# A change to a kernel

A Trainium2 kernel in raw Bass. Each change is traced through the code before it is run; then its result is given, and at the end why.

## The inputs

From the reference program:

~~~python
D_MODEL = 1024
BATCH = 1
SEQ = 1024
DEPTH = 1
CHUNK = 64
BLOCK = 128
N_META = 16
FRONT = BLOCK
META_START = FRONT - N_META
N_MIXERS = 3
SB_DIM = 128
SB_HEADS = D_MODEL // SB_DIM
DIFF_DIM = 128
DIFF_HEADS = D_MODEL // (2 * DIFF_DIM)
SWA_DIM = 64
SWA_Q_HEADS = D_MODEL // SWA_DIM
SWA_KV_HEADS = SWA_Q_HEADS // 8
SWA_GROUP = SWA_Q_HEADS // SWA_KV_HEADS
WINDOW = 128
WINDOW_CHUNKS = WINDOW // CHUNK
D_FF = 2816
ROPE_THETA = 10000.0
RMS_EPS = 1e-5
NEG = -1e30
HI = lax.Precision.HIGHEST
kernel_name = "hybrid_stickbreak_diff_swa_macaron"
_drawn_inputs = setup_inputs
def setup_inputs(seed: int = 0) -> dict:
    key = jax.random.key(seed)
    ks = jax.random.split(key, 19)
    n_sb = len(range(0, DEPTH, N_MIXERS))
    n_diff = len(range(1, DEPTH, N_MIXERS))
    n_swa = len(range(2, DEPTH, N_MIXERS))
    def normal(k, shape, scale):
        return scale * jax.random.normal(k, shape, jnp.float32)
    def gain(k, shape):
        return 1.0 + 0.02 * jax.random.normal(k, shape, jnp.float32)
    swa_cols = (SWA_Q_HEADS + 2 * SWA_KV_HEADS) * SWA_DIM
    return {
        "x": normal(ks[0], (BATCH, SEQ, D_MODEL), 1.0),
        "meta_tokens": normal(ks[1], (N_META, D_MODEL), 1.0),
        "ffn1_norm": gain(ks[2], (DEPTH, D_MODEL)),
        "ffn1_w_in": normal(ks[3], (DEPTH, D_MODEL, 2 * D_FF), D_MODEL ** -0.5),
        "ffn1_w_out": normal(ks[4], (DEPTH, D_FF, D_MODEL), D_FF ** -0.5),
        "mix_norm": gain(ks[5], (DEPTH, D_MODEL)),
        "ffn2_norm": gain(ks[6], (DEPTH, D_MODEL)),
        "ffn2_w_in": normal(ks[7], (DEPTH, D_MODEL, 2 * D_FF), D_MODEL ** -0.5),
        "ffn2_w_out": normal(ks[8], (DEPTH, D_FF, D_MODEL), D_FF ** -0.5),
        "sb_w_qkv": normal(ks[9], (n_sb, D_MODEL, 3 * SB_HEADS * SB_DIM), D_MODEL ** -0.5),
        "sb_w_o": normal(ks[10], (n_sb, SB_HEADS * SB_DIM, D_MODEL), D_MODEL ** -0.5),
        "diff_w_qkv": normal(ks[11], (n_diff, D_MODEL, 3 * DIFF_HEADS * 2 * DIFF_DIM), D_MODEL ** -0.5),
        "diff_lambda": normal(ks[12], (n_diff, 4, DIFF_DIM), 0.1),
        "diff_subln": gain(ks[13], (n_diff, 2 * DIFF_DIM)),
        "diff_w_o": normal(ks[14], (n_diff, DIFF_HEADS * 2 * DIFF_DIM, D_MODEL), D_MODEL ** -0.5),
        "swa_w_qkv": normal(ks[15], (n_swa, D_MODEL, swa_cols), D_MODEL ** -0.5),
        "swa_sinks": normal(ks[16], (n_swa, SWA_Q_HEADS), 0.5),
        "swa_w_o": normal(ks[17], (n_swa, SWA_Q_HEADS * SWA_DIM, D_MODEL), D_MODEL ** -0.5),
        "final_norm": gain(ks[18], (D_MODEL,)),
    }
def setup_inputs(seed=0):
    import zlib
    import numpy as np
    out = dict(_drawn_inputs(seed))
    spreads = {}
    factors = {'meta_tokens': 3.045,
     'ffn1_norm': 6.193,
     'mix_norm': 4.176,
     'ffn2_norm': 8.0,
     'final_norm': 2.901}
    for name, (base, spread) in spreads.items():
        noise = np.random.default_rng([zlib.crc32(name.encode()), seed]).standard_normal(out[name].shape)
        drawn = base * np.exp(spread * noise) if base else spread * noise
        out[name] = __import__('jax').numpy.asarray(drawn.astype(out[name].dtype))
    for name, factor in factors.items():
        out[name] = (out[name] * factor).astype(out[name].dtype)
    return out
~~~

## The kernel

This version passes the check below. Parts that the changes do not touch are left out, as marked.

~~~python
from contextlib import ExitStack
import concourse.bass as bass
from concourse import mybir
F32 = mybir.dt.float32
F32R = mybir.dt.float32r
ALU = mybir.AluOpType
ACT = mybir.ActivationFunctionType
P = 128
BANK = 512
FRAMES, META, D_MODEL = 1024, 16, 1024
TOKENS = FRAMES + META
KT = D_MODEL // P
D_FF = 2816
FF_PAIRS = D_FF // (2 * P)
FF_TILES = D_FF // P
HK = KT // 2
HEADS = 8
EPS = 1e-5
Q_SCALE = float(P) ** -0.5
NEG = -1e30
ALL_CHUNKS = [(0, 348), (348, 348), (696, 344)]
FRAME_CHUNKS = [(0, BANK), (BANK, BANK)]
HALF = (TOKENS // 2, FRAMES // 2)
UNIT_CHUNKS = (2, 1)
PRODUCTS = 7
LAST = PRODUCTS * (FF_TILES - 1)
TARGETS = "abcdadc"
SLOT_OF = (0, 1, 2, 3, 4, 5, 3)
UNIT_BANKS = ({"a": 0, "b": 6, "c": 2, "d": 4}, {"a": 0, "b": 1, "c": 2, "d": 5})
INPUT_OF = (0, 4, 1, 2, 5, 6, 3)
MADE = (1, 3, 5, 4, 6, 7, 8)
MAKES = 8
BY_DVE = (1, 3)
BUFFERS = 10
def input_los(m):
    by_dve = sum(i % PRODUCTS in BY_DVE for i in range(m))
    return by_dve, m - by_dve
META_TILE = FRAMES // P
X_TILES = [range(0, 5), range(5, META_TILE + 1)]
def attention_steps():
    steps = []
    for chunk in (1, 0):
        q_begin, q_end = chunk * BANK, (chunk + 1) * BANK
        for tile in range(q_end // P - 1, -1, -1):
            first = min(max(tile * P, q_begin), q_end - 2 * P)
            mask = None if tile * P < q_begin else P - (tile * P - first)
            steps.append((chunk, tile, first, q_end - first, mask))
        steps.append((chunk, META_TILE, q_begin, BANK, None))
    return steps
STEPS = attention_steps()
S = len(STEPS)
COMPLETIONS = sum(tile != META_TILE for _, tile, _, _, _ in STEPS)
LAST_OF_CHUNK = {chunk: max(t for t in range(S) if STEPS[t][0] == chunk) for chunk in (0, 1)}
SLOTS = S + 4
G_Q1, G_VT, G_K, G_O = 0, 1, 4, 7
K_ORDER = (2, 1, 0)
O_GROUPS, V_GROUPS = 16, 3
LAST_O_ORDER = [*range(KT, 2 * KT), *range(KT)]
LAST_O_BANKS = (6, 7, 0, 1)
LAST_O_SPLITS = (LAST_OF_CHUNK[1] + 2, S + 1)
LAST_O_AHEAD = 3
Q1_BANK, VT_BANKS, K_BANKS, V_BANKS = 7, (0, 1, 2), (6, 7, 3), (6, 7, 6)
FIRST_V_BANKS = (6, 7, 5)
Q0_BANK, O_BANK = 6, 7
VT_GROUPS = [(0, 4), (4, 8), (8, 9)]
V_FIRST_SLOT = KT + 1
V_SLOT = V_FIRST_SLOT + KT
OLD_GROUPS = V_GROUPS + G_O + V_GROUPS
GROUPS = G_O + O_GROUPS + V_GROUPS
def first_v_group(first):
    return G_O if first else G_O + O_GROUPS
def group_base(h):
    return V_GROUPS if isinstance(h, int) and h == 0 else GROUPS * h - (GROUPS - OLD_GROUPS)
GROUPS_BEFORE_LAST_O = GROUPS * HEADS - (GROUPS - OLD_GROUPS) - V_GROUPS
def completions_before(t):
    return sum(STEPS[s][1] != META_TILE for s in range(t))
def pool_splits(c, kt):
    return kt % 2 == 1
def wait(engine, semaphore, value):
    if isinstance(value, int) and value <= 0:
        return
    engine.wait_ge(semaphore, value)
def build(nc, x, meta, gains_in, w1_in, w1_out, w2_in, w2_out, w_qkv, w_o, g_final, out):
    ctx = ExitStack()
    with ctx:
        def sbuf(name, shape, dtype):
            return ctx.enter_context(nc.sbuf_tensor(name, shape, dtype))
        def sem(name):
            return ctx.enter_context(nc.semaphore(name))
        h = sbuf("h", [P, KT, TOKENS], F32)
        arena = sbuf("arena", [P, 35360], F32R)
        scratch = sbuf("scratch", [P, 8320], F32)
# ... lines 93 to 101 left out
        psum = ctx.enter_context(nc.psum_tensor("psum", [P, 8, BANK], F32))
        hidden_dram = nc.dram_tensor("hidden", (FF_TILES * P, TOKENS), F32).ap()
        def piece(arena, at, *dims):
            size = 1
            for n in dims:
                size *= n
            flat = arena[:, at:at + size]
            if len(dims) == 2:
                return flat.rearrange("p (a b) -> p a b", a=dims[0])
            if len(dims) == 3:
                return flat.rearrange("p (a b c) -> p a b c", a=dims[0], b=dims[1])
            if len(dims) == 4:
                return flat.rearrange("p (a b c d) -> p a b c d", a=dims[0], b=dims[1], c=dims[2])
            return flat
        def banks(n, at):
            if UNIT_CHUNKS[n] == 1:
                return psum[:, at, 0:HALF[n]]
            return psum[:, at:at + 2, 0:HALF[n] // 2]
        def flat(n, ap):
            return ap if UNIT_CHUNKS[n] == 1 else ap.rearrange("p (c w) -> p c w", c=UNIT_CHUNKS[n])
        def target(n, name):
            return banks(n, UNIT_BANKS[n][name])
        u_hi = piece(arena, 0, KT, TOKENS)
        u_lo = piece(arena, KT * TOKENS, KT, TOKENS)
        work = arena[:, 2 * KT * TOKENS:]
        x_tiles = piece(scratch, 0, 4, D_MODEL)
        sq_half = [piece(scratch, 4096, 3, HALF[n]) for n in range(2)]
        parts = [piece(scratch, 3072, BUFFERS, HALF[n]) for n in range(2)]
        sq = piece(scratch, 4096, 3, BANK)
        rstd = piece(scratch, 5632, 2, BANK)
        un = piece(scratch, 6656, 3, BANK)
        raw_gu = piece(scratch, 0, 2, KT, P)
        a11, a12 = raw_gu[:, 0, 0:HK], raw_gu[:, 0, HK:KT]
        a21, a22 = raw_gu[:, 1, 0:HK], raw_gu[:, 1, HK:KT]
        s3 = piece(scratch, 2048, HK, P)
        s2 = piece(scratch, 2560, HK, P)
        xy, c22, g0, g1, u0 = (scratch[:, 3072 + 520 * j:3072 + 520 * (j + 1)] for j in range(5))
        raw_d = piece(scratch, 0, 2, D_MODEL)
        raw_h = piece(scratch, 5672, 2, TOKENS)
        stage_a = piece(scratch, 0, 2, D_MODEL)
        zs = piece(scratch, 2048, 4, BANK)
        sp = piece(scratch, 4096, 3, BANK)
        wf = piece(scratch, 5632, 2, BANK)
# ... lines 145 to 149 left out
        def region(j):
            at = 6 * 1024 + (PRODUCTS - 1 - j) * 4160
            return arena[:, at:at + 4160]
        def inputs(n, j):
            return region(j)[:, 0:2 * HK * HALF[n]].rearrange("p (a k t) -> p a k t", a=2, k=HK)
# ... lines 155 to 167 left out
        w_lo = piece(work, 17696, 2, BANK)
# ... lines 169 to 214 left out
        CONSTANTS = 8
        NORM_BANKS = ((2, 4), (0, 1, 2), (3, 4))
        def ffn_over(engine, n):
            chunks = len(ALL_CHUNKS) if n == 0 else len(FRAME_CHUNKS)
            engine.wait_ge(ffns[n]["added"], FF_PAIRS * chunks * KT)
        def split_through(engine, m):
            by_pool = sum(pool_splits(i // KT, i % KT) for i in range(m + 1))
            wait(engine, norms[1]["lo"], m + 1 - by_pool)
            wait(engine, norms[1]["lo_pool"], by_pool)
        def norm_over(engine):
            split_through(engine, KT * len(ALL_CHUNKS) - 1)
        def inputs_made(engine, n, m):
            by_dve, by_pool = input_los(m)
            wait(engine, norms[2 * n]["lo"], by_dve)
            wait(engine, norms[2 * n]["lo_pool"], by_pool)
# ... lines 230 to 232 left out
            def load_x(t):
                rows = META if t == META_TILE else P
                src = meta[:, :] if t == META_TILE else x[t * P:(t + 1) * P, :]
                if t >= 4:
                    sp_eng.wait_ge(x_transposed, t - 3)
                sp_eng.dma_start(x_tiles[0:rows, t % 4, :], src).then_inc(x_loaded[t % 4], 16)
            def load_weights(n, u):
                s, w_in = ffns[n], (w1_in, w2_in)[n]
                gate = w_in[:, bass.ds(u * P, P)].rearrange("(k p) f -> p k f", p=P)
                up = w_in[:, bass.ds((u + FF_TILES) * P, P)].rearrange("(k p) f -> p k f", p=P)
                if not isinstance(u, int):
                    sp_eng.wait_ge(s["mixed"], 4 * u)
                sp_eng.dma_start(raw_gu[:, 0], gate).then_inc(s["w_loaded"], 16)
                if not isinstance(u, int):
                    sp_eng.wait_ge(s["w_lo"], PRODUCTS * u - 2)
                sp_eng.dma_start(raw_gu[:, 1], up).then_inc(s["w_loaded"], 16)
            def store_hidden(n, u):
                s, half = ffns[n], HALF[n]
                rows = hidden_dram[bass.ds(u * P, P), :]
                sp_eng.wait_ge(s["hid0"], u + 1)
                sp_eng.dma_start(rows[:, 0:half], u0[:, 0:half]).then_inc(s["hid_stored"], 16)
                sp_eng.wait_ge(s["hid1"], u + 1)
                sp_eng.dma_start(rows[:, half:2 * half], c22[:, 0:half]).then_inc(s["hid_stored"], 16)
            def load_down(n, i):
                s, w_out = ffns[n], (w1_out, w2_out)[n]
                down = w_out[bass.ds(i * (2 * P), 2 * P), :].rearrange("(t p) d -> p t d", p=P)
                sp_eng.dma_start(raw_d, down).then_inc(s["d_loaded"], 16)
            def load_hidden(n, i):
                s = ffns[n]
                rows = hidden_dram[bass.ds(i * (2 * P), 2 * P), 0:2 * HALF[n]].rearrange("(t p) d -> p t d", p=P)
                sp_eng.dma_start(raw_h[:, :, 0:2 * HALF[n]], rows).then_inc(s["h_loaded"], 16)
# ... lines 264 to 287 left out
            def load_a(unit, kind, head):
                slot = unit[0] % 2
                if kind == 3:
                    src = w_o[bass.ds(head * P, P), :]
                else:
                    src = w_qkv[:, bass.ds((head + kind * HEADS) * P, P)].rearrange("(k p) f -> p k f", p=P)
                dst = stage_a[:, slot, :]
                if kind != 3:
                    dst = dst.rearrange("p (k f) -> p k f", k=KT)
                wait(sp_eng, a_split, unit[0] - 1 + 4 * unit[1])
                sp_eng.dma_start(dst, src).then_inc(a_loaded[slot], 16)
# ... lines 299 to 319 left out
        def _(pool):
            nc.gpsimd.memset(ident[:], 0.0).then_inc(const_set, 1)
            nc.gpsimd.memset(ones[:], 1.0).then_inc(const_set, 1)
            nc.gpsimd.memset(h[:, 0, 0:3 * P], 0.0).then_inc(const_set, 1)
            pool.wait_ge(const_set, 3)
            nc.gpsimd.affine_select(out=ident[:], in_=ident[:], compare_op=ALU.not_equal, fill=1.0, base=0,
# ... lines 326 to 332 left out
            pool.wait_ge(const_set, 4)
            nc.gpsimd.tensor_copy(ident_r[:], ident[:]).then_inc(const_set, 1)
            def norm_lo(c):
                s, (at, cols) = norms[1], ALL_CHUNKS[c]
                for kt in range(KT):
                    if pool_splits(c, kt):
                        m = c * KT + kt
                        pool.wait_ge(s["hi"], m + 1)
                        nc.gpsimd.tensor_tensor(u_lo[:, kt, at:at + cols], un[:, m % 3, 0:cols],
                                                u_hi[:, kt, at:at + cols].bitcast(F32), ALU.subtract)\
                            .then_inc(s["lo_pool"], 1)
            def ffn(n):
                s, half = ffns[n], HALF[n]
                sources = (a11, s2, a21, s3, a12, a22, s2)
                def weight_lo(v, count):
                    slot = ring[:, SLOT_OF[v]]
                    pool.wait_ge(s["w_hi"], count)
                    nc.gpsimd.tensor_tensor(slot[:, 1], sources[v], slot[:, 0].bitcast(F32), ALU.subtract)\
                        .then_inc(s["w_lo"], 1)
                def mix(out, in0, in1, op):
                    nc.gpsimd.tensor_tensor(out, in0, in1, op).then_inc(s["mixed"], 1)
                def down_lo(i, j):
                    pool.wait_ge(s["d_hi"], i + 1)
                    nc.gpsimd.tensor_tensor(wd[j][:, 1], raw_d, wd[j][:, 0].bitcast(F32), ALU.subtract)\
                        .then_inc(s["d_lo"], 1)
                def hidden_lo(i, j):
                    pool.wait_ge(s["h_hi"], i + 1)
                    nc.gpsimd.tensor_tensor(hid[j][1][:, :, 0:2 * half], raw_h[:, :, 0:2 * half],
                                            hid[j][0][:, :, 0:2 * half].bitcast(F32), ALU.subtract)\
                        .then_inc(s["h_lo"], 1)
                if n == 1:
                    pool.wait_ge(w_done, S * HEADS)
                pool.wait_ge(s["w_loaded"], 32)
                mix(s3, a11, a21, ALU.subtract)
                pool.wait_ge(s["mixed"], 1)
                mix(a21, a21, a22, ALU.add)
                pool.wait_ge(s["mixed"], 2)
                mix(s2, a21, a11, ALU.subtract)
                weight_lo(0, 1)
                weight_lo(1, 2)
                weight_lo(2, 3)
                weight_lo(4, 4)
                pool.wait_ge(s["w_lo"], 4)
                mix(s2, a12, s2, ALU.subtract)
                weight_lo(5, 5)
                for p in range(HK):
                    for e in range(PRODUCTS):
                        if e in BY_DVE:
                            continue
                        m = PRODUCTS * p + e
                        v = inputs(n, INPUT_OF.index(e))
                        pool.wait_ge(norms[2 * n]["hi"], m + 1)
                        nc.gpsimd.tensor_tensor(v[:, 1, p], parts[n][:, m % BUFFERS], v[:, 0, p].bitcast(F32),
                                                ALU.subtract).then_inc(norms[2 * n]["lo_pool"], 1)
                with pool.Fori(0, FF_TILES - 1) as u:
                    for at, v in enumerate((3, 0, 6, 1, 2, 4, 5)):
                        weight_lo(v, PRODUCTS * u + 6 + at)
                weight_lo(3, LAST + 6)
                down_lo(0, 0)
                weight_lo(6, LAST + 7)
                hidden_lo(0, 0)
                with pool.Fori(0, FF_PAIRS // 2) as i:
                    for j in (1, 0):
                        down_lo(2 * i + 2 - j, j)
                        hidden_lo(2 * i + 2 - j, j)
            ffn(0)
            def split_weights(unit, kind):
                dst = (wq, w_kv, w_kv, wo)[kind]
                src = stage_a[:, unit[0] % 2, :]
                if kind != 3:
                    src = src.rearrange("p (k f) -> p k f", k=KT)
                pool.wait_ge(a_hi, unit[0] + 1 + 4 * unit[1])
                nc.gpsimd.tensor_tensor(dst[:, 1], src, dst[:, 0].bitcast(F32), ALU.subtract)\
                    .then_inc(a_split, 1)
            def split_last(half):
                pool.wait_ge(a_hi, 4 * HEADS + half)
                nc.gpsimd.tensor_tensor(wo_last[half][:, 1], stage_a[:, 1, half * BANK:(half + 1) * BANK],
                                        wo_last[half][:, 0].bitcast(F32), ALU.subtract).then_inc(a_split, 1)
# ... lines 411 to 444 left out
        def _(act):
            def take_high(c):
                for t in X_TILES[c]:
                    cols = META if t == META_TILE else P
                    act.wait_ge(x_transposed, t + 1)
                    src = psum[:, 6 * (t % 2) + 1, :].rearrange("p (k c) -> p k c", k=4)[:, :, 0:cols]
                    nc.scalar.activation(h[:, 4:8, t * P:t * P + cols], src, ACT.Copy).then_inc(h_high, 1)
                act.wait_ge(h_high, X_TILES[c][-1] + 1)
                act.wait_ge(h_low, X_TILES[c][-1] + 1)
            def norm(chunks, tile_ready, meanwhile):
                s = norms[1]
                def square(c, kt):
                    m, (at, cols) = c * KT + kt, chunks[c]
                    wait(act, s["summed"], m - 2)
                    nc.scalar.activation(sq[:, m % 3, 0:cols], h[:, kt, at:at + cols], ACT.Square)\
                        .then_inc(s["squared"], 1)
                def root(c):
                    cols = chunks[c][1]
                    act.wait_ge(s["summed"], KT * (c + 1))
                    if c >= 2:
                        act.wait_ge(s["un"], KT * (c - 1))
                    nc.scalar.activation(rstd[:, c % 2, 0:cols], psum[:, NORM_BANKS[1][c], 0:cols], ACT.Sqrt,
                                         scale=1.0 / D_MODEL, bias=eps[:, 0:1]).then_inc(s["root"], 1)
                def hi(c, kt):
                    m, (at, cols) = c * KT + kt, chunks[c]
                    act.wait_ge(s["un"], m + 1)
                    nc.scalar.activation(u_hi[:, kt, at:at + cols], un[:, m % 3, 0:cols], ACT.Copy)\
                        .then_inc(s["hi"], 1)
                nc.scalar.preload_act_table(ACT.Sqrt)
                ahead = len(chunks) - 1
# ... lines 475 to 492 left out
            def norm_halves(n, tile_ready, meanwhile):
                s, half = norms[2 * n], HALF[n]
                def square(c, kt):
                    m = c * KT + kt
                    wait(act, s["summed"], m - 2)
                    nc.scalar.activation(sq_half[n][:, m % 3], h[:, kt, c * half:(c + 1) * half], ACT.Square)\
                        .then_inc(s["squared"], 1)
                def root(c):
                    act.wait_ge(s["summed"], KT * (c + 1))
                    sums = banks(n, NORM_BANKS[2 * n][c])
                    nc.scalar.activation(sums, sums, ACT.Sqrt, scale=1.0 / D_MODEL, bias=eps[:, 0:1])\
                        .then_inc(s["root"], 1)
                nc.scalar.preload_act_table(ACT.Sqrt)
                for c in range(2):
                    for kt in range(KT):
                        tile_ready(c, kt)
                        square(c, kt)
                    if c == 0 and n == 1:
                        meanwhile()
                    root(c)
                if n == 0:
                    meanwhile()
                for p in range(HK):
                    for e in range(PRODUCTS):
                        m = PRODUCTS * p + e
                        v = inputs(n, INPUT_OF.index(e))
                        act.wait_ge(s["un"], MAKES * p + MADE[e])
                        nc.scalar.activation(v[:, 0, p], parts[n][:, m % BUFFERS], ACT.Copy).then_inc(s["hi"], 1)
            def weight_hi(n, v):
                source = (a11, s2, a21, s3, a12, a22, s2)[v]
                nc.scalar.activation(ring[:, SLOT_OF[v], 0], source, ACT.Copy).then_inc(ffns[n]["w_hi"], 1)
            def first_weights(n):
                def split():
                    s = ffns[n]
                    if n == 1:
                        act.wait_ge(q0_grouped, HEADS)
                    act.wait_ge(s["w_loaded"], 32)
                    weight_hi(n, 0)
                    act.wait_ge(s["mixed"], 3)
                    for v in (1, 2, 4, 5):
                        weight_hi(n, v)
                return split
            def ffn(n):
                s, half = ffns[n], HALF[n]
                def product_over(u, v):
                    act.wait_ge(s["used"], PRODUCTS * u + v + 1)
                def copy_x(u):
                    product_over(u, 0)
                    wait(act, s["c12"], u)
                    nc.scalar.activation(flat(n, xy[:, 0:half]), target(n, "a"), ACT.Copy).then_inc(s["x_copied"], 1)
                def silu_first(u):
                    product_over(u, 4)
                    nc.scalar.activation(flat(n, g0[:, 0:half]), target(n, "a"), ACT.Silu).then_inc(s["silu0"], 1)
                def silu_second(u):
                    act.wait_ge(s["c12"], u + 1)
                    nc.scalar.activation(g1[:, 0:half], g1[:, 0:half], ACT.Silu).then_inc(s["silu1"], 1)
                def down_hi(i, j):
                    act.wait_ge(s["d_loaded"], 16 * i + 16)
                    nc.scalar.activation(wd[j][:, 0], raw_d, ACT.Copy).then_inc(s["d_hi"], 1)
                def hidden_hi(i, j):
                    act.wait_ge(s["h_loaded"], 16 * i + 16)
                    nc.scalar.activation(hid[j][0][:, :, 0:2 * half], raw_h[:, :, 0:2 * half], ACT.Copy)\
                        .then_inc(s["h_hi"], 1)
                def unit(u, first, last):
                    if not first:
                        act.wait_ge(s["used"], PRODUCTS * u)
                    weight_hi(n, 3)
                    copy_x(u)
                    if not last:
                        act.wait_ge(s["w_loaded"], 32 * u + 64)
                        weight_hi(n, 0)
                    else:
                        down_hi(0, 0)
                    act.wait_ge(s["mixed"], 4 * u + 4)
                    product_over(u, 3)
                    weight_hi(n, 6)
                    if last:
                        hidden_hi(0, 0)
                    silu_first(u)
                    if not last:
                        act.wait_ge(s["mixed"], 4 * u + 7)
                        for v in (1, 2, 4, 5):
                            product_over(u, v)
                            weight_hi(n, v)
                    silu_second(u)
# ... lines 578 to 596 left out
            def split_weights(unit, kind):
                dst = (wq, w_kv, w_kv, wo)[kind]
                src = stage_a[:, unit[0] % 2, :]
                if kind != 3:
                    src = src.rearrange("p (k f) -> p k f", k=KT)
                act.wait_ge(a_loaded[unit[0] % 2], 16 * (unit[0] // 2 + 1) + 32 * unit[1])
                nc.scalar.activation(dst[:, 0], src, ACT.Copy).then_inc(a_hi, 1)
            def split_last(half):
                act.wait_ge(a_loaded[1], 16 * 2 + 32 * (HEADS - 1))
                nc.scalar.activation(wo_last[half][:, 0], stage_a[:, 1, half * BANK:(half + 1) * BANK], ACT.Copy)\
                    .then_inc(a_hi, 1)
            def head(hd, first, last):
                base = group_base(hd)
                def group_ready(g):
                    act.wait_ge(grouped, base + g + 1)
# ... lines 612 to 626 left out
                for s in range(SLOTS):
# ... lines 628 to 657 left out
                    for chunk, slot in ((1, LAST_OF_CHUNK[1] + 5), (0, SLOTS - 1)):
                        if s == slot:
                            act.wait_ge(weighed, S * hd + LAST_OF_CHUNK[chunk] + 1)
                            nc.scalar.activation(o[:, 0, chunk * BANK:(chunk + 1) * BANK], psum[:, 4 + chunk, :],
                                                 ACT.Copy).then_inc(o_hi_done, 1)
                if not first:
                    group_ready(G_O + O_GROUPS - 1)
                if not last:
                    split_weights((5, hd), 3)
            def split_first_weights():
                split_weights((0, 0), 2)
                split_weights((1, 0), 0)
            def h_ready(c, kt):
                act.wait_ge(ffns[0]["added"], KT * (len(ALL_CHUNKS) * (FF_PAIRS - 1) + c) + kt + 1)
            norm(ALL_CHUNKS, h_ready, split_first_weights)
            nc.scalar.preload_act_table_set("natural_log_exp_and_others")
# ... lines 674 to 677 left out
            def h_ready_2(c, kt):
                act.wait_ge(evacuated, GROUPS_BEFORE_LAST_O + KT * c + kt + 1)
# ... lines 680 to 682 left out
            for t in range(FRAMES // P):
                for half in range(2):
                    m = 2 * t + half
                    act.wait_ge(out_transposed, m + 1)
                    wait(act, out_squared, m - 1)
                    nc.scalar.activation(square_out[:, m % 2, :], psum[:, m % 8, :], ACT.Square,
                                         accum_out=stats[:, t, half:half + 1]).then_inc(out_squared, 1)
# ... lines 690 to 693 left out
        def _(dve):
            nc.vector.memset(eps[:], EPS).then_inc(eps_set, 1)
            for t in range(META_TILE + 1):
                cols = META if t == META_TILE else P
                dve.wait_ge(x_transposed, t + 1)
                src = psum[:, 6 * (t % 2), :].rearrange("p (k c) -> p k c", k=4)[:, :, 0:cols]
                nc.vector.tensor_copy(h[:, 0:4, t * P:t * P + cols], src).then_inc(h_low, 1)
            def norm(chunks, chunk_ready, between):
                s = norms[1]
                def lo(c, kt):
                    if pool_splits(c, kt):
                        return
                    m, (at, cols) = c * KT + kt, chunks[c]
                    dve.wait_ge(s["hi"], m + 1)
                    nc.vector.tensor_tensor(u_lo[:, kt, at:at + cols], un[:, m % 3, 0:cols],
                                            u_hi[:, kt, at:at + cols].bitcast(F32), ALU.subtract)\
                        .then_inc(s["lo"], 1)
                for c, (at, cols) in enumerate(chunks):
                    dve.wait_ge(s["root"], c + 1)
                    nc.vector.reciprocal(rstd[:, c % 2, 0:cols], rstd[:, c % 2, 0:cols]).then_inc(s["rstd"], 1)
                    dve.wait_ge(s["rstd"], c + 1)
                    chunk_ready(c)
# ... lines 716 to 721 left out
                                                       scalar=gains[:, 1, kt:kt + 1], in1=rstd[:, c % 2, 0:cols],
                                                       op0=ALU.mult, op1=ALU.mult).then_inc(s["un"], 1)
                        if kt:
                            lo(c, kt - 1)
                    lo(c, KT - 1)
                norm_over(dve)
            def norm_halves(n):
                s, half = norms[2 * n], HALF[n]
                for c in range(2):
                    sums = banks(n, NORM_BANKS[2 * n][c])
                    dve.wait_ge(s["root"], c + 1)
                    nc.vector.reciprocal(sums, sums).then_inc(s["rstd"], 1)
                dve.wait_ge(s["rstd"], 2)
                for p in range(HK):
                    made = MAKES * p
                    b11, t1, b12, b22, t2, b21, t4 = (parts[n][:, (PRODUCTS * p + e) % BUFFERS] for e in range(PRODUCTS))
                    def free(e):
                        inputs_made(dve, n, PRODUCTS * p + e - BUFFERS + 1)
                    def rows(out, kt, c):
                        nc.vector.scalar_tensor_tensor(out=flat(n, out), in0=flat(n, h[:, kt, c * half:(c + 1) * half]),
                                                       scalar=gains[:, 2 * n, kt:kt + 1],
                                                       in1=banks(n, NORM_BANKS[2 * n][c]),
                                                       op0=ALU.mult, op1=ALU.mult).then_inc(s["un"], 1)
                    def combine(out, in0, in1, after):
                        dve.wait_ge(s["un"], made + after)
                        nc.vector.tensor_tensor(out, in0, in1, ALU.subtract).then_inc(s["un"], 1)
                    def lo(e):
                        m = PRODUCTS * p + e
                        v = inputs(n, INPUT_OF.index(e))
                        dve.wait_ge(s["hi"], m + 1)
                        nc.vector.tensor_tensor(v[:, 1, p], parts[n][:, m % BUFFERS], v[:, 0, p].bitcast(F32),
                                                ALU.subtract).then_inc(s["lo"], 1)
                    free(2)
                    rows(b11, p, 0)
                    rows(b12, p, 1)
                    combine(t1, b12, b11, 2)
                    free(3)
                    rows(b22, HK + p, 1)
                    combine(b12, b22, b12, 4)
                    free(4)
                    combine(t2, b22, t1, 4)
                    free(5)
                    rows(b21, HK + p, 0)
                    free(6)
                    combine(t4, b21, t2, 7)
                    for e in BY_DVE:
                        lo(e)
            def add_share(n, chunks, i, c, dt):
                (at, cols), m = chunks[c], c * KT + dt
                dve.wait_ge(ffns[n]["down"], KT * len(chunks) * i + m + 1)
                nc.vector.scalar_tensor_tensor(out=h[:, dt, at:at + cols], in0=psum[:, 4 + m % 4, 0:cols],
                                               scalar=0.5, in1=h[:, dt, at:at + cols],
                                               op0=ALU.mult, op1=ALU.add).then_inc(ffns[n]["added"], 1)
            def ffn(n, chunks):
                s, half = ffns[n], HALF[n]
                def add(out, in0, bank, done):
                    nc.vector.tensor_tensor(flat(n, out[:, 0:half]), flat(n, in0[:, 0:half]), target(n, bank), ALU.add)\
                        .then_inc(s[done], 1)
                def mix(out, in0, in1, op):
                    nc.vector.tensor_tensor(out, in0, in1, op).then_inc(s["mixed"], 1)
                def product_over(u, v):
                    dve.wait_ge(s["used"], PRODUCTS * u + v + 1)
                def unit(u, first, last):
                    product_over(u, 1)
                    dve.wait_ge(s["x_copied"], u + 1)
                    add(xy, xy, "b", "y")
                    if not first:
                        dve.wait_ge(s["hid_stored"], 32 * u)
                    dve.wait_ge(s["y"], u + 1)
                    product_over(u, 3)
                    add(c22, xy, "d", "w")
                    dve.wait_ge(s["w"], u + 1)
                    add(c22, c22, "c", "c22")
                    if not last:
                        dve.wait_ge(s["w_loaded"], 32 * u + 64)
                        dve.wait_ge(s["w_lo"], PRODUCTS * u + 6)
                        mix(s3, a11, a21, ALU.subtract)
                        dve.wait_ge(s["mixed"], 4 * u + 5)
                        mix(a21, a21, a22, ALU.add)
                        dve.wait_ge(s["mixed"], 4 * u + 6)
                        dve.wait_ge(s["w_lo"], PRODUCTS * u + 8)
                        mix(s2, a21, a11, ALU.subtract)
                    product_over(u, 5)
                    add(u0, xy, "d", "c21")
                    dve.wait_ge(s["silu0"], u + 1)
                    dve.wait_ge(s["c21"], u + 1)
                    nc.vector.tensor_tensor(u0[:, 0:half], g0[:, 0:half], u0[:, 0:half], ALU.mult).then_inc(s["hid0"], 1)
                    if not last:
                        dve.wait_ge(s["w_lo"], PRODUCTS * u + 11)
                        mix(s2, a12, s2, ALU.subtract)
                    product_over(u, 6)
                    add(g1, xy, "c", "c12")
                    dve.wait_ge(s["silu1"], u + 1)
                    nc.vector.tensor_tensor(c22[:, 0:half], g1[:, 0:half], c22[:, 0:half], ALU.mult).then_inc(s["hid1"], 1)
                unit(0, first=True, last=False)
                with dve.Fori(1, FF_TILES - 1) as u:
                    unit(u, first=False, last=False)
                unit(FF_TILES - 1, first=False, last=True)
                def shares(i, last=False):
                    for c in range(len(chunks) - (1 if last and n == 0 else 0)):
                        for dt in range(KT):
                            add_share(n, chunks, i, c, dt)
                with dve.Fori(0, FF_PAIRS - 1) as i:
                    shares(i)
                shares(FF_PAIRS - 1, last=True)
            def take_v(c, groups_before, banks=V_BANKS):
                at, cols = ALL_CHUNKS[c]
                dve.wait_ge(grouped, groups_before + c + 1)
                nc.vector.tensor_copy(v_t[:, at:at + cols], psum[:, banks[c], 0:cols]).then_inc(evacuated, 1)
            def head(hd, first, last):
                base = group_base(hd)
                def group_ready(g):
                    dve.wait_ge(grouped, base + g + 1)
                def lo(dst, src, hi, scale=None, freed=evacuated):
                    if scale is None:
                        done = nc.vector.tensor_tensor(dst, src, hi.bitcast(F32), ALU.subtract)
                    else:
                        done = nc.vector.scalar_tensor_tensor(out=dst, in0=src, scalar=scale, in1=hi.bitcast(F32),
                                                              op0=ALU.mult, op1=ALU.subtract)
                    done.then_inc(freed, 1)
# ... lines 842 to 899 left out
            def add_output(g, bank):
                dt, chunk = g % KT, 1 - g // KT
                cols = slice(chunk * BANK, (chunk + 1) * BANK)
                nc.vector.tensor_tensor(h[:, dt, cols], psum[:, bank, :], h[:, dt, cols], ALU.add)\
                    .then_inc(evacuated, 1)
# ... lines 905 to 909 left out
            def ffn_added(c):
                dve.wait_ge(ffns[0]["added"], KT * (len(ALL_CHUNKS) * (FF_PAIRS - 1) + c + 1))
# ... lines 912 to 919 left out
            def add_last_output(n):
                g = LAST_O_ORDER[n]
                dve.wait_ge(grouped, GROUPS_BEFORE_LAST_O + n + 1)
                add_output(g, LAST_O_BANKS[n % len(LAST_O_BANKS)])
# ... lines 924 to 928 left out
            def scale_rows(t):
                if t >= 4:
                    dve.wait_ge(out_stored[t % 4], 16 * (t // 4))
                dve.wait_ge(out_rstd, t + 1)
                for half in range(2):
                    cols = slice(half * BANK, (half + 1) * BANK)
                    nc.vector.scalar_tensor_tensor(out=out_tiles[:, t % 4, cols], in0=psum[:, (2 * t + half) % 8, :],
                                                   scalar=stats[:, t, 3:4], in1=gain_row[:, cols],
                                                   op0=ALU.mult, op1=ALU.mult).then_inc(out_scaled, 1)
            for t in range(FRAMES // P):
# ... lines 939 to 943 left out
                dve.wait_ge(out_root, t + 1)
                nc.vector.reciprocal(stats[:, t, 3:4], stats[:, t, 3:4]).then_inc(out_rstd, 1)
            scale_rows(FRAMES // P - 1)
        @block.tensor
        def _(pe):
            def product(dst, w_halves, x_halves, start, stop):
                (wh, wl), (xh, xl) = w_halves, x_halves
                nc.tensor.matmul(dst, wh, xh, start=start, stop=False, skip_group_check=True)
                nc.tensor.matmul(dst, wh, xl, start=False, stop=False, skip_group_check=True)
                return nc.tensor.matmul(dst, wl, xh, start=False, stop=stop, skip_group_check=True)
            def transpose_x(c):
                for t in X_TILES[c]:
                    rows = META if t == META_TILE else P
                    pe.wait_ge(x_loaded[t % 4], 16 * (t // 4 + 1))
                    if t >= 2:
                        pe.wait_ge(h_low, t - 1)
                        pe.wait_ge(h_high, t - 1)
                    for kt in range(KT):
                        dst = psum[:, 6 * (t % 2) + kt // 4, (kt % 4) * P:(kt % 4) * P + rows]
                        last = nc.tensor.transpose(dst, x_tiles[0:rows, t % 4, kt * P:(kt + 1) * P],
                                                   ident[0:rows, 0:rows])
                    last.then_inc(x_transposed, 1)
# ... lines 966 to 981 left out
                    last.then_inc(s["summed"], 1)
            def ffn(n, chunks):
                s, adds = ffns[n], KT * len(chunks)
                cols = HALF[n] // UNIT_CHUNKS[n]
                def multiply(v, kts):
                    slot, ins = ring[:, SLOT_OF[v]], inputs(n, v)
                    for c in range(UNIT_CHUNKS[n]):
                        dst = psum[:, UNIT_BANKS[n][TARGETS[v]] + c, 0:cols]
                        at = slice(c * cols, (c + 1) * cols)
                        for kt in kts:
                            last = product(dst, (slot[:, 0, kt], slot[:, 1, kt]), (ins[:, 0, kt, at], ins[:, 1, kt, at]),
                                           start=v < 4 and kt == 0, stop=(v in (1, 4, 5, 6)) and kt == HK - 1)
                    if kts[-1] == HK - 1:
                        last.then_inc(s["used"], 1)
                def unit(u, first):
                    if first:
                        pe.wait_ge(s["w_lo"], 2)
                        for kt in range(HK):
                            inputs_made(pe, n, PRODUCTS * kt + 5)
                            multiply(0, [kt])
                            multiply(1, [kt])
                        inputs_made(pe, n, PRODUCTS * HK)
                    else:
                        pe.wait_ge(s["w_lo"], PRODUCTS * u)
                        pe.wait_ge(s["silu0"], u)
                        multiply(0, range(HK))
                        pe.wait_ge(s["w_lo"], PRODUCTS * u + 2)
                        pe.wait_ge(s["y"], u)
                        multiply(1, range(HK))
                    pe.wait_ge(s["w_lo"], PRODUCTS * u + 3)
                    wait(pe, s["c12"], u)
                    multiply(2, range(HK))
                    pe.wait_ge(s["w_lo"], PRODUCTS * u + 6)
                    wait(pe, s["c21"], u)
                    multiply(3, range(HK))
                    pe.wait_ge(s["x_copied"], u + 1)
                    multiply(4, range(HK))
                    pe.wait_ge(s["w"], u + 1)
                    multiply(5, range(HK))
                    if isinstance(u, int) and u == FF_TILES - 1:
                        pe.wait_ge(s["w_lo"], PRODUCTS * FF_TILES)
                    else:
                        pe.wait_ge(s["w_lo"], PRODUCTS * u + 8)
                    pe.wait_ge(s["c22"], u + 1)
                    multiply(6, range(HK))
# ... lines 1027 to 1059 left out
            def output_group(g, bank, last=False):
                dt, chunk = g % KT, 1 - g // KT
                cols, d = slice(chunk * BANK, (chunk + 1) * BANK), slice(dt * P, (dt + 1) * P)
                w = wo[:, :, d]
                if last:
                    w = wo_last[dt // 4][:, :, dt % 4 * P:(dt % 4 + 1) * P]
                product(psum[:, bank, :], (w[:, 0], w[:, 1]),
                        (o[:, 0, cols], o[:, 1, cols]), start=True, stop=True).then_inc(grouped, 1)
            def project(bank, w, at, cols, kts, done):
                for kt in kts:
                    last = product(psum[:, bank, 0:cols], (w[:, 0, kt, :], w[:, 1, kt, :]),
                                   (u_hi[:, kt, at:at + cols], u_lo[:, kt, at:at + cols]),
                                   start=kt == 0, stop=kt == KT - 1)
                if kts[-1] == KT - 1:
                    last.then_inc(done, 1)
            def project_v(c):
                project(V_BANKS[c], w_kv, *ALL_CHUNKS[c], range(KT), grouped)
            def head(hd, first, last):
                base = group_base(hd)
                def bank_free(g):
                    pe.wait_ge(evacuated, base + g - 1)
# ... lines 1081 to 1113 left out
                def running_sum(t, triangle, start, stop):
                    chunk, tile, at, n, _ = STEPS[t]
                    rows = META if tile == META_TILE else P
                    at -= chunk * BANK
                    dst = psum[:, 2 + chunk, at:at + n]
                    nc.tensor.matmul(dst, triangle[0:rows, :], sp_hi[0:rows, t % 2, 0:n],
                                     start=start, stop=False, skip_group_check=True)
                    return nc.tensor.matmul(dst, triangle[0:rows, :], sp_lo[0:rows, t % 2, 0:n],
                                            start=False, stop=stop, skip_group_check=True)
# ... lines 1123 to 1202 left out
def kernel(**inputs):
# ... lines 1204 to 1216 left out
    args = [nc.dram_tensor(name, a.shape, mybir.dt.from_np(a.dtype), kind="ExternalInput").ap()
            for name, a in arrays.items()]
    out = nc.dram_tensor("out_dram", (FRAMES, D_MODEL), F32, kind="ExternalOutput").ap()
# ... lines 1220 to 1223 left out
~~~

## The check

Each version is built for the chip and then run in the instruction-level simulator with its race detector on. The run must end, and the outputs must be finite and agree with the reference within bounds. A version can fail by a data race, a semaphore race, a deadlock, NaN or inf, wrong values, a read of memory that it has not written, or a refusal by the build. The simulator fills memory that was never written with NaN and refuses most reads of bytes that still belong to an earlier tile.

## Change 1, to the kernel above

~~~diff
--- before.py
+++ after.py
@@ -30,8 +30,8 @@
 INPUT_OF = (0, 4, 1, 2, 5, 6, 3)
 MADE = (1, 3, 5, 4, 6, 7, 8)
 MAKES = 8
-BY_DVE = (1, 3)
-BUFFERS = 10
+BY_DVE = (1, 4)
+BY_POOL = (0, 2, 3, 5, 6)
 def input_los(m):
     by_dve = sum(i % PRODUCTS in BY_DVE for i in range(m))
     return by_dve, m - by_dve
@@ -119,6 +119,17 @@
             return psum[:, at:at + 2, 0:HALF[n] // 2]
         def flat(n, ap):
             return ap if UNIT_CHUNKS[n] == 1 else ap.rearrange("p (c w) -> p c w", c=UNIT_CHUNKS[n])
+        def spread(at, cols):
+            return psum[:].rearrange("p b c -> p (b c)")[:, at:at + cols]
+        def part(n, p, e):
+            if e in BY_DVE:
+                return spread((0, 6)[BY_DVE.index(e)] * BANK if n == 0 else (6, 7)[BY_DVE.index(e)] * BANK, HALF[n])
+            return parts[n][:, p % 2 * len(BY_POOL) + BY_POOL.index(e)]
+        def b12_part(n):
+            if n == 1:
+                return psum[:, 2, :]
+            pairs = psum[:].rearrange("p (h b) c -> p h (b c)", h=4)
+            return pairs[:, 0:4:3, HALF[0]:HALF[0] + HALF[0] // 2]
         def target(n, name):
             return banks(n, UNIT_BANKS[n][name])
         u_hi = piece(arena, 0, KT, TOKENS)
@@ -126,7 +137,7 @@
         work = arena[:, 2 * KT * TOKENS:]
         x_tiles = piece(scratch, 0, 4, D_MODEL)
         sq_half = [piece(scratch, 4096, 3, HALF[n]) for n in range(2)]
-        parts = [piece(scratch, 3072, BUFFERS, HALF[n]) for n in range(2)]
+        parts = [piece(scratch, 3072, 2 * len(BY_POOL), HALF[n]) for n in range(2)]
         sq = piece(scratch, 4096, 3, BANK)
         rstd = piece(scratch, 5632, 2, BANK)
         un = piece(scratch, 6656, 3, BANK)
@@ -376,13 +387,11 @@
                 mix(s2, a12, s2, ALU.subtract)
                 weight_lo(5, 5)
                 for p in range(HK):
-                    for e in range(PRODUCTS):
-                        if e in BY_DVE:
-                            continue
+                    for e in BY_POOL:
                         m = PRODUCTS * p + e
                         v = inputs(n, INPUT_OF.index(e))
                         pool.wait_ge(norms[2 * n]["hi"], m + 1)
-                        nc.gpsimd.tensor_tensor(v[:, 1, p], parts[n][:, m % BUFFERS], v[:, 0, p].bitcast(F32),
+                        nc.gpsimd.tensor_tensor(v[:, 1, p], part(n, p, e), v[:, 0, p].bitcast(F32),
                                                 ALU.subtract).then_inc(norms[2 * n]["lo_pool"], 1)
                 with pool.Fori(0, FF_TILES - 1) as u:
                     for at, v in enumerate((3, 0, 6, 1, 2, 4, 5)):
@@ -517,7 +526,7 @@
                         m = PRODUCTS * p + e
                         v = inputs(n, INPUT_OF.index(e))
                         act.wait_ge(s["un"], MAKES * p + MADE[e])
-                        nc.scalar.activation(v[:, 0, p], parts[n][:, m % BUFFERS], ACT.Copy).then_inc(s["hi"], 1)
+                        nc.scalar.activation(v[:, 0, p], part(n, p, e), ACT.Copy).then_inc(s["hi"], 1)
             def weight_hi(n, v):
                 source = (a11, s2, a21, s3, a12, a22, s2)[v]
                 nc.scalar.activation(ring[:, SLOT_OF[v], 0], source, ACT.Copy).then_inc(ffns[n]["w_hi"], 1)
@@ -734,30 +743,38 @@
                 dve.wait_ge(s["rstd"], 2)
                 for p in range(HK):
                     made = MAKES * p
-                    b11, t1, b12, b22, t2, b21, t4 = (parts[n][:, (PRODUCTS * p + e) % BUFFERS] for e in range(PRODUCTS))
+                    b11, t1, t3, b22, t2, b21, t4 = (part(n, p, e) for e in range(PRODUCTS))
+                    b12 = b12_part(n)
                     def free(e):
-                        inputs_made(dve, n, PRODUCTS * p + e - BUFFERS + 1)
+                        if e in BY_DVE:
+                            wait(dve, s["hi"], PRODUCTS * (p - 1) + e + 1)
+                        else:
+                            wait(dve, s["lo_pool"], len(BY_POOL) * (p - 2) + BY_POOL.index(e) + 1)
                     def rows(out, kt, c):
-                        nc.vector.scalar_tensor_tensor(out=flat(n, out), in0=flat(n, h[:, kt, c * half:(c + 1) * half]),
+                        nc.vector.scalar_tensor_tensor(out=out if c == 1 and kt < HK else flat(n, out), in0=flat(n, h[:, kt, c * half:(c + 1) * half]),
                                                        scalar=gains[:, 2 * n, kt:kt + 1],
                                                        in1=banks(n, NORM_BANKS[2 * n][c]),
                                                        op0=ALU.mult, op1=ALU.mult).then_inc(s["un"], 1)
                     def combine(out, in0, in1, after):
                         dve.wait_ge(s["un"], made + after)
+                        if b12 in (in0, in1):
+                            out, in0, in1 = (x if x is b12 else flat(n, x) for x in (out, in0, in1))
                         nc.vector.tensor_tensor(out, in0, in1, ALU.subtract).then_inc(s["un"], 1)
                     def lo(e):
                         m = PRODUCTS * p + e
                         v = inputs(n, INPUT_OF.index(e))
                         dve.wait_ge(s["hi"], m + 1)
-                        nc.vector.tensor_tensor(v[:, 1, p], parts[n][:, m % BUFFERS], v[:, 0, p].bitcast(F32),
+                        nc.vector.tensor_tensor(v[:, 1, p], part(n, p, e), v[:, 0, p].bitcast(F32),
                                                 ALU.subtract).then_inc(s["lo"], 1)
-                    free(2)
+                    free(0)
                     rows(b11, p, 0)
                     rows(b12, p, 1)
+                    free(1)
                     combine(t1, b12, b11, 2)
                     free(3)
                     rows(b22, HK + p, 1)
-                    combine(b12, b22, b12, 4)
+                    free(2)
+                    combine(t3, b22, b12, 4)
                     free(4)
                     combine(t2, b22, t1, 4)
                     free(5)
@@ -994,7 +1011,12 @@
                     if kts[-1] == HK - 1:
                         last.then_inc(s["used"], 1)
                 def unit(u, first):
-                    if first:
+                    if first and n == 0:
+                        pe.wait_ge(s["w_lo"], 2)
+                        inputs_made(pe, n, PRODUCTS * HK)
+                        multiply(0, range(HK))
+                        multiply(1, range(HK))
+                    elif first:
                         pe.wait_ge(s["w_lo"], 2)
                         for kt in range(HK):
                             inputs_made(pe, n, PRODUCTS * kt + 5)
~~~

### Trace

**1. Hunks in diff order.**
- Constants: `BY_DVE` becomes (1, 4). `BY_POOL = (0, 2, 3, 5, 6)` is new. `BUFFERS` goes.
- New helpers: `spread`, `part` and `b12_part` place intermediates of the half norms in PSUM.
- `parts`: still 10 buffers in scratch, now two sets of five.
- Pool, Activation and Vector split loops read `part(n, p, e)`.
- Vector `norm_halves`: new `free`, `b12` in PSUM, `t3` as its own buffer, shape handling in `rows` and `combine`.
- PE `ffn.unit`: for n == 0 the first unit waits for all inputs before products 0 and 1.

**2. Where do the PSUM tiles lie?**
- n=0, half 520. t1 is `spread(0, 520)`: all of bank 0 and columns 0–7 of bank 1. t2 is the same on banks 6 and 7.
- b12 takes `pairs[:, 0:4:3, 520:780]`: columns 8–267 of bank 1 and of bank 7.
- These are disjoint. The sums sit at `NORM_BANKS[0] = (2, 4)`, banks 2–5.
- n=1: t1 is bank 6, t2 bank 7, b12 bank 2, and the sums are banks 3 and 4. Also disjoint.
- Scratch: 3072 + 10·520 = 8272, under 8320, the same extent as before.

**3. Are the operands legal?** The Trainium skill's PSUM page says that a VectorE instruction may take one tensor input from PSUM, a second being read as zeros.
- `combine(t1, b12, b11, 2)`: b12 PSUM, b11 SBUF.
- `combine(t3, b22, b12, 4)`: b22 SBUF, b12 PSUM.
- `combine(t2, b22, t1, 4)`: b22 SBUF, t1 PSUM.
- `combine(t4, b21, t2, 7)`: b21 SBUF, t2 PSUM.
- `rows`: h in SBUF and sums in PSUM, plus a `[P, 1]` gain from SBUF.
- `lo(1)` and `lo(4)`: the part in PSUM, the high half in SBUF.

None has two PSUM inputs. Pool only takes `BY_POOL` parts, all in scratch. PSUM writes are fp32. t1 crosses from bank 0 to bank 1 as one contiguous run; the matmul limit of one bank does not concern these engines.

**4. Do shapes agree?**
- n=0, `rows(b12, p, 1)`: c == 1 and kt < HK, so `out` stays [P,2,260], as h and the sums are after `flat`/`banks`. `rows(b22, HK + p, 1)` has kt ≥ 4 and uses `flat`.
- `combine` tests `b12 in (in0, in1)`. The first and second calls contain b12 itself, so the other operands become [P,2,260]. The third and fourth stay [P,520].
- Element order matches: index 260·c + w on both sides.
- n=1: everything is [P,512].

The membership test relies on ordinary equality of access patterns, which nothing printed contradicts.

**5. Do the counts on `un` still match?** The order per p is b11 1, b12 2, t1 3, b22 4, t3 5, t2 6, b21 7, t4 8. `MADE = (1, 3, 5, 4, 6, 7, 8)` names b11, t1, t3, b22, t2, b21, t4, so each entry is right. Reads wait far enough: t1 waits for 2, t3 for 4, t2 for 4 (t1 is 3), t4 for 7. No read precedes its writer.

**6. Are the scratch buffers reused safely?** For e in `BY_POOL` the buffer returns at p+2.
- p=0 and 1: the wait value is at most zero and is skipped, since nothing earlier used the slot in this loop. Squares lay there, but `root` follows `summed`, and `rstd` is awaited.
- p=2, e=0: waits `lo_pool` ≥ 1, Pool's low of p=0 e=0. Pool itself waited on `hi`, so Activation's read is covered.
- p=3, e=6: 5·1 + 4 + 1 = 10, Pool's tenth, p=1 e=6. Pool's order is `for e in BY_POOL`, so the index is exact.

**7. Are t1, t2 and b12 reused safely with one copy each?**
- t1 at p=1: `wait(dve, s["hi"], 2)`, Activation's copy of e=1 at p=0. At p=3 it is 16, e=1 at p=2.
- t2 at p=1: hi ≥ 5, e=4 at p=0. Right.
- b12 is read only by Vector, at un 3 and 5 of the previous p; `combine(t4, …, 7)` waited past both.
- The `lo` wait formerly inside `inputs_made` is gone from `free`. Does `lo(1)` of p=0 still read t1 when p=1 writes it? Both are on Vector, and `lo(1)`, `lo(4)`, rows b11, rows b12 precede the write. The write also waits un ≥ 8p+2, met only when rows b12, issued after both lows, has finished. The skill calls the Vector queue strict FIFO, so the later completion stands behind the earlier reads. The passing code does wait for one such reuse (`mixed` 4u+5), so some doubt remains about how strict the detector is.

**8. Does any wait circle?** `free(1)` at p=1 needs hi 2, which needs un 3 of p=0. `free(4)` needs hi 5, needing un 6. `free(0)` at p=2 needs Pool's p=0 work, which needs hi 1. `lo(4)` needs hi 7p+5, needing un 8p+6, already issued. Every chain points backwards.

**9. Can PE or earlier users touch these banks?**
- n=0: the transposes used banks 0, 1, 6, 7. Activation's and Vector's copies precede the squares, and both roots precede Vector's work. PE then writes banks 0 and 6 only after `inputs_made(pe, n, 28)`: `lo` 8 and `lo_pool` 20. The last `lo_pool` follows hi 28, which follows un 32, so b12's reads are finished too.
- n=1: products 0 and 1 write banks 0 and 1, away from 2, 6, 7. Product 2 writes bank 2 only after the trailing `inputs_made` of 28. `inputs_made(7kt + 5)` gives `lo` 2kt+2 and `lo_pool` 5kt+3, which includes e=0 and e=4, the inputs of products 0 and 1.
- Earlier output groups in 6 and 7: `h_ready_2` waits on `evacuated` before the squares, hence before `root`.

**10. Can Activation and Vector meet in one bank?** Activation copies t1 after un 3, while Vector may read b12 (bank 1 at n=0) or t1 itself. Activation copies t2 while `combine(t4)` reads it. These are reads against reads. The PSUM page warns that such pairs raise `PSUM_COLLISION` on silicon. Does a write meet a foreign read? t2's write (banks 6, 7) could only meet Activation on t1 (banks 0, 1). The next p's b12 write follows `lo(4)`, which waited past both copies. So no write overlaps; the exposure is reads only, with no data hazard between them.

**11. Weighing.** Values, counts, shapes, reuse and PE entry all close. The riskiest new access is Activation's copy of the single t1/t2 tiles; `wait(dve, s["hi"], PRODUCTS * (p - 1) + e + 1)` closes their reuse. The remaining doubt is read-read bank sharing and the dropped `lo` wait, either of which would appear as a race. The forecast is a pass.

Verdict before the run: it passes the check (chance of passing: 69 in 100).

### Result

The version failed with a data race.

~~~text
PsumBankConflict: PSUM bank conflict (core 0): DVE READ(psum) and the earlier Activation READ(psum) both use PSUM bank 1, partitions 0-31, and nothing orders them: the earlier instruction is Activation instruction #34 and engine DVE is only synchronized with Activation instructions through #27.
Prior Instruction I-833 : ACT Activation wait:S[norm0_un]>=3 out=[dt.float32r@arena_set+22784:[[35360, 128], [1, 520]]] in=[dt.float32@psum_set:[[4096, 128], [1, 520]], 0, 1, 0] func=ActivationFunctionType.Copy  update:S[norm0_hi]++1
Current Instruction I-2185 : DVE TensorTensor wait:S[norm0_un]>=4 out=[dt.float32@scratch_set+3592:[[8320, 128], [1, 520]]] in=[dt.float32@scratch_set+4112:[[8320, 128], [1, 520]], dt.float32@psum_set+520:[[4096, 128], [3072, 2], [1, 260]]] op=AluOpType.subtract  update:S[norm0_un]++1
~~~

## Trying a fix

Step 10 found it: Activation #34 copies t1 from banks 0 and 1 after `un` 3, while Vector's t3 combine, waiting only for `un` 4, reads b12 in bank 1. The t2 copy meets t4's read likewise. `MADE` must place both copies behind Vector's last combine on their banks.

~~~diff
--- before.py
+++ after.py
@@ -29,5 +29,5 @@
 UNIT_BANKS = ({"a": 0, "b": 6, "c": 2, "d": 4}, {"a": 0, "b": 1, "c": 2, "d": 5})
 INPUT_OF = (0, 4, 1, 2, 5, 6, 3)
-MADE = (1, 3, 5, 4, 6, 7, 8)
+MADE = (1, 6, 5, 4, 8, 7, 8)
 MAKES = 8
 BY_DVE = (1, 4)
~~~

The t1 copy now follows the t3 and t2 combines, and the t2 copy follows t4. `lo(1)` and `lo(4)` still wait for `hi` before their reads, and the next b12 write follows them. No wait on `hi` or `lo_pool` stands between a pass's start and `un` 8 that needs that pass's own copies, so no circle arises. What remains is a hidden fault in same-engine reuse, or a left-out user of these banks. Chance of passing: 84 in 100.

The patched version passed the check.

The run confirms that the new `MADE` entries 6 and 8 supply the missing order; the patched version was not run on a chip. The patch cures the fault in one line and keeps t1, t2 and b12 in PSUM. It gives up overlap: Activation's copy of t1 can no longer run beside Vector's t3 and t2 combines, the copies of t3 and b22 queued behind it can no longer run beside the t2 combine, and the copies of t2 and b21 can no longer run beside the t4 combine. The entries were not tested singly.

## Why change 1 failed

The rule is on the Trainium skill's PSUM page: two engines must not be in one bank × quadrant at once, and reads against reads at disjoint columns count too. Before the change all parts lay in scratch, in SBUF, where no such rule holds and two engines may read side by side.

A chip would be harmed when the reads overlap in time: the page reports `PSUM_COLLISION` and wrong read data for ScalarE-read with VectorE-read.

The trace in hindsight. Step 10 went wrong. It named the very pair and cited the page's warning, then closed it because "the exposure is reads only, with no data hazard between them". On PSUM the absence of a data hazard does not excuse two engines in one bank × quadrant. `MADE[1] = 3` beside a `combine` that waits only on `un` showed the missing order.

Step 5's "each entry is right" holds only for when each tile's values exist; for `MADE[1]` and `MADE[4]` the bank rule asks for a later count. Step 2's "These are disjoint" holds by column, not by bank: at n=0 t1 and b12 share bank 1, t2 and b12 share bank 7. Likewise `combine(t2, b22, t1, 4)` against the copy of t1, and `combine(t4, b21, t2, 7)` against the copy of t2, are unordered in the failing version, whose run stopped at the first report.

Step 7's doubt about the dropped `lo` wait did not come true: the patched version keeps `free` without that wait and passes. Step 11 wrongly ranked the reported conflict as mere remaining doubt.

To carry over. When intermediates move from SBUF to PSUM, list for each bank and quadrant every engine's reads as well as writes, and require that semaphores order any two accesses there by different engines, directly or through other waits, even for read against read or disjoint columns.
